# A change to a kernel

A Trainium2 kernel in raw Bass. Each change is traced through the code before it is run; then its result is given, and at the end why.

## The inputs

From the reference program:

~~~python
D_MODEL = 2048
BATCH = 1
SEQ = 256
DEPTH = 2
N_MIXERS = 2
N_HEADS = 16
HEAD_DIM = D_MODEL // N_HEADS
D_FF = 4 * D_MODEL
CONV_WIDTH = 3
Q_BLOCK = 128
N_ATTN_LAYERS = (DEPTH + 1) // 2
N_CONV_LAYERS = DEPTH // 2
N_MOD = 6
DEEPNORM_ALPHA = (2.0 * DEPTH) ** 0.25
DEEPNORM_BETA = (8.0 * DEPTH) ** -0.25
LN_EPS = 1e-5
MOD_INIT_SCALE = 0.1
kernel_name = "hybrid_stickbreak_shortconv_deepnorm_adaln"
_drawn_inputs = setup_inputs
def setup_inputs(seed: int = 0) -> dict:
    key = jax.random.key(seed)
    ks = jax.random.split(key, 20)
    d, f = D_MODEL, D_FF
    nrm = jax.random.normal
    x = nrm(ks[0], (BATCH, SEQ, d), jnp.float32)
    c = nrm(ks[1], (BATCH, d), jnp.float32)
    mod_w = nrm(ks[2], (DEPTH, d, N_MOD * d), jnp.float32) * (d ** -0.5) * MOD_INIT_SCALE
    mod_b = nrm(ks[3], (DEPTH, N_MOD * d), jnp.float32) * 0.01
    ln_g = 1.0 + 0.02 * nrm(ks[4], (DEPTH, 2, d), jnp.float32)
    ln_b = 0.02 * nrm(ks[5], (DEPTH, 2, d), jnp.float32)
    v_col_scale = jnp.concatenate([jnp.ones((2 * d,), jnp.float32),
                                   jnp.full((d,), DEEPNORM_BETA, jnp.float32)])
    attn_w_qkv = nrm(ks[6], (N_ATTN_LAYERS, d, 3 * d), jnp.float32) * (d ** -0.5) * v_col_scale
    attn_w_o = nrm(ks[7], (N_ATTN_LAYERS, d, d), jnp.float32) * (d ** -0.5) * DEEPNORM_BETA
    conv_w_in = nrm(ks[8], (N_CONV_LAYERS, d, 3 * d), jnp.float32) * (d ** -0.5)
    conv_w = nrm(ks[9], (N_CONV_LAYERS, CONV_WIDTH, d), jnp.float32) * (CONV_WIDTH ** -0.5)
    conv_b = nrm(ks[10], (N_CONV_LAYERS, d), jnp.float32) * 0.01
    conv_w_out = nrm(ks[11], (N_CONV_LAYERS, d, d), jnp.float32) * (d ** -0.5) * DEEPNORM_BETA
    mlp_w1 = nrm(ks[12], (DEPTH, d, f), jnp.float32) * (d ** -0.5) * DEEPNORM_BETA
    mlp_b1 = nrm(ks[13], (DEPTH, f), jnp.float32) * 0.01
    mlp_w2 = nrm(ks[14], (DEPTH, f, d), jnp.float32) * (f ** -0.5) * DEEPNORM_BETA
    mlp_b2 = nrm(ks[15], (DEPTH, d), jnp.float32) * 0.01
    return {"x": x, "c": c, "mod_w": mod_w, "mod_b": mod_b, "ln_g": ln_g, "ln_b": ln_b,
            "attn_w_qkv": attn_w_qkv, "attn_w_o": attn_w_o,
            "conv_w_in": conv_w_in, "conv_w": conv_w, "conv_b": conv_b, "conv_w_out": conv_w_out,
            "mlp_w1": mlp_w1, "mlp_b1": mlp_b1, "mlp_w2": mlp_w2, "mlp_b2": mlp_b2}
def setup_inputs(seed=0):
    import zlib
    import numpy as np
    out = dict(_drawn_inputs(seed))
    spreads = {}
    factors = {'mod_b': 5.646, 'conv_b': 8.0, 'mlp_b1': 8.0, 'mlp_b2': 5.372}
    for name, (base, spread) in spreads.items():
        noise = np.random.default_rng([zlib.crc32(name.encode()), seed]).standard_normal(out[name].shape)
        drawn = base * np.exp(spread * noise) if base else spread * noise
        out[name] = __import__('jax').numpy.asarray(drawn.astype(out[name].dtype))
    for name, factor in factors.items():
        out[name] = (out[name] * factor).astype(out[name].dtype)
    return out
~~~

## The kernel

This version passes the check below. Parts that the changes do not touch are left out, as marked.

~~~python
from contextlib import ExitStack
import numpy as np
import concourse.bass as bass
from concourse import mybir
F32 = mybir.dt.float32
F32R = mybir.dt.float32r
ALU = mybir.AluOpType
ACT = mybir.ActivationFunctionType
P = 128
CREDIT_RAW = 8
CREDIT_SPLIT = 4
CREDIT_BANKS = 2
# ... lines 13 to 15 left out
def build_trunk(nc, x, c, mod_w, mod_b, ln_g, ln_b, attn_w_qkv, attn_w_o,
                conv_w_in, conv_w, conv_b, conv_w_out, mlp_w1, mlp_b1, mlp_w2, mlp_b2, out):
    _, T, D = x.shape
    DEPTH = mod_w.shape[0]
    FF = mlp_w1.shape[2]
    KT = D // P
    TT = T // P
    HEADS = KT
    GC = 512
    GT = GC // P
    NCH = 8
# ... lines 27 to 29 left out
    SLOTS = 4
# ... lines 31 to 36 left out
    assert DEPTH == 2 and T == 2 * P and KT == 16 and conv_w.shape[1] == 3
    W_O = 3 * NG
    W_MLP = [W_O + NG, 0]
# ... lines 40 to 43 left out
    W_TAIL = [W_O, W_CIN - NG, W_COUT, W_END - NG]
# ... lines 45 to 53 left out
    LEADING = 6
    VISITS = ([(0, g, (0,)) for g in range(LEADING)] + [(0, g, (1,)) for g in range(LEADING)]
              + [(0, g, (0, 1)) for g in range(LEADING, QKV)]
# ... lines 57 to 59 left out
    N_VISITS = len(VISITS)
    QC = QKV * PART_CH
    BANK0 = N_VISITS - W_O
    def goes_on(v):
        return LEADING <= v < 2 * LEADING or QKV + LEADING <= v < N_VISITS
    MODT = UNITS * KT
    RING = 5
    WIDE = 2 * GC
# ... lines 68 to 87 left out
    def gates_split(b):
        return sum(is_gate(i) for i in range(b + 1))
    def reduced(b):
        return sum(not is_gate(i) for i in range(2, b + 1))
    def mods_written(b):
        return 2 * STARTS + sum(not is_gate(i) for i in range(STARTS, b + 1))
    def chained(i):
        if i < START_TILES:
            return i // PAIRS * PART_OPS + 2 * (i % PAIRS + 1)
        return 2 * PART_OPS + i - START_TILES + 1
    def tile_loaded(i):
        return 16 * sum(2 if s < START_TILES else 1 for s in range(i % RING, i + 1, RING))
    def block_chained(b):
        return PART_OPS * (b + 1) if b < 2 else chained(KT * b - 1)
    AHEAD = 4
    N_O, N_HEADS, N_MLP0 = W_O * NCH, W_O * NCH + SLOTS, W_MLP[0] * NCH
    FIRST_STEP = LEADING
    TILES_FIRST = START_TILES
# ... lines 106 to 111 stand in the diff
    TWO_TILES = (10, 13, 16, 18, 30, 36, 42, 48, 54, 60, 66, 71, 76, 81, 86, 90)
    NO_TILES = (19, 20, 21, 22, 23)
    def start_tile(n):
        return PAIRS + (n - 1) * PAIRS // (LEADING - 1)
    def tiles_early(n):
        if n < N_O:
            return 0 if n <= FIRST_STEP or n in NO_TILES else 2 if n in TWO_TILES else 1
        return int(n < N_HEADS + 20)
    TURN_BEHIND = {5: (0,), 6: (1,), 7: (2, 3)}
    H_HIGH_ORDER = [(0, 0), (0, 1), (0, 2), (1, 0), (1, 1), (0, 3), (1, 2), (1, 3)]
    H_LOW_ORDER = [(0, 0), (0, 1), (1, 0), (0, 2), (1, 1), (0, 3), (1, 2), (1, 3)]
    def h_highs(n, t, q):
        return n * TT * NG + H_HIGH_ORDER.index((t, q)) + 1
    def h_lows(n, t, q):
        return n * TT * NG + H_LOW_ORDER.index((t, q)) + 1
    TILES_OF = [tiles_early(n) for n in range(N_MLP0)]
    done = TILES_FIRST + N_HEAD_TILES + sum(TILES_OF)
    for n0, n1, unit in ((N_MLP0 + 8, W_TAIL[1] * NCH + 20, UNITS + SHIFT_F),
                         (W_CIN * NCH + 8, W_COUT * NCH + 20, UNITS + SCALE_F),
                         (W_MLP[1] * NCH + 12, W_MLP[1] * NCH + 160, UNITS + GATE_F)):
        first, last, free = done, block_of(unit) * KT, 0
        TILES_OF += [0] * (n0 - len(TILES_OF))
        while done < last:
            n, now = len(TILES_OF), 0
            wanted = first + (n - n0 + 1) * (last - first) / (n1 - n0)
            while n >= free and done + now < min(wanted, last) and now < 2:
                now += 1
                if (done + now) % KT == 0:
                    b = (done + now) // KT
# ... lines 141 to 143 left out
            done += now
# ... lines 145 to 156 left out
    ctx = ExitStack()
    with ctx:
        def sb(name, shape, dt=F32):
            return ctx.enter_context(nc.sbuf_tensor(name, shape, dt))
        def sem(name):
            return ctx.enter_context(nc.semaphore(name))
        with ExitStack() as early:
            q_t = early.enter_context(nc.sbuf_tensor("q_t", [P, KT, T], F32))
            k_t = early.enter_context(nc.sbuf_tensor("k_t", [P, KT, T], F32))
            v_tok = early.enter_context(nc.sbuf_tensor("v_tok", [P, TT, D], F32))
            early.enter_context(nc.sbuf_tensor("under_res", [P, TT, D], F32))
        with ExitStack() as early:
            early.enter_context(nc.sbuf_tensor("under_hid", [P, 2, KT, T], F32R))
            spare_high = early.enter_context(nc.sbuf_tensor("spare_high", [P, SPARES, CK, GC], F32R))
            spare_low = early.enter_context(nc.sbuf_tensor("spare_low", [P, SPARES, CK, GC], F32R))
        hid_high = sb("hid_high", [P, KT, T], F32R)
        hid_low = sb("hid_low", [P, KT, T], F32R)
        y = sb("y", [P, KT, T])
        res = sb("res", [P, TT, D])
        h_high = sb("h_high", [P, KT, T], F32R)
        h_low = sb("h_low", [P, KT, T], F32R)
        raw = sb("raw", [P, NCH, CK, GC])
        w_high = sb("w_high", [P, SLOTS, CK, GC], F32R)
        w_low = sb("w_low", [P, SLOTS, CK, GC], F32R)
        mod_raw = sb("mod_raw", [P, RING, WIDE])
# ... lines 182 to 187 stand in the diff
        soft = [sig_rows[:, i * ZC:(i + 1) * ZC] for i in range(2)]
        sp = [sig_rows[:, (2 + i) * ZC:(3 + i) * ZC] for i in range(3)]
        gate_high = sb("gate_high", [P, WIDE], F32R)
        with ExitStack() as before_heads:
            gate_low = before_heads.enter_context(nc.sbuf_tensor("gate_low", [P, WIDE], F32R))
        probs = sb("probs", [P, 3, ZC])
        vrow = sig_rows[:, 0:5 * P].rearrange("p (b n) -> p b n", b=5)
        vec = sb("vec", [P, V_ALL])
        mod = sb("mod", [P, DEPTH * MODT])
        cond = sb("cond", [P, 2, KT])
        coef = sb("coef", [P, LNS - 1, 3, KT])
        coef0 = sb("coef0", [P, KT])
# ... lines 200 to 206 stand in the diff
        roots = sb("roots", [P, TT, 3])
# ... lines 208 to 214 stand in the diff
        def turned_sums(b):
            return bank[4], bank[1 if b == HEADS_BLOCK else 7]
        c_ps = bank[5][:, 0:KT]
        def start_ps(v):
            return bank[2 * (v % 2)], bank[2 * (v % 2) + 1]
        def x_in_ps(k):
            return bank[5 + k % GT // 2][:, T * (k % 2):T * (k % 2 + 1)]
        def h0_pieces(b):
            if b == 0:
                return [(slice(k, k + 1), stage[:, 0, k:k + 1]) for k in range(GT // 2)]
            return [(start_tiles(b), stage[:, 0, GT // 2:GT] if b == 1 else stage[:, (b - 1) % 2])]
# ... lines 226 to 231 stand in the diff
        x_in = sem("x_in")
        gate_in = sem("gate_in")
        rows_in = sem("rows_in")
        y_in = sem("y_in")
        consts = sem("consts")
        raw_in = [sem(f"raw_in{j}") for j in range(NCH)]
        mod_in = [sem(f"mod_in{r}") for r in range(RING)]
        raw_used = sem("raw_used")
        high_done = sem("high_done")
        chunk_mult = sem("chunk_mult")
        banks_free = sem("banks_free")
        parts_out = sem("parts_out")
        post_done = sem("post_done")
        rows_done = sem("rows_done")
        half_mult = sem("half_mult")
        rows_turned = sem("rows_turned")
        pads = sem("pads")
        hidden_high = sem("hidden_high")
        squared = sem("squared")
        mod_chain = sem("mod_chain")
        gate_upper = sem("gate_upper")
        gate_split = sem("gate_split")
        mod_sums = sem("mod_sums")
        mod_reduced = sem("mod_reduced")
        mod_done = sem("mod_done")
        gate_done = sem("gate_done")
        turned = sem("turned")
        turned_out = sem("turned_out")
        cond_act = sem("cond_act")
        cond_dve = sem("cond_dve")
        coefs = sem("coefs")
        h_act = sem("h_act")
# ... lines 264 to 271 stand in the diff
        ln_tmp = sem("ln_tmp")
        ln_res = sem("ln_res")
        ln_stat = sem("ln_stat")
        ln_chain = sem("ln_chain")
        root_act = sem("root_act")
        xn_done = sem("xn_done")
        xn_turned = sem("xn_turned")
        x_free = sem("x_free")
        h_high_done = sem("h_high_done")
        h_done = sem("h_done")
        res_done = sem("res_done")
        pre_tmp = sem("pre_tmp")
        out_mean = sem("out_mean")
        out_done = sem("out_done")
        out_dma = sem("out_dma")
        qkv_rows = attn_w_qkv[0].rearrange("(k p) n -> p k n", p=P)
        wo_rows = attn_w_o[0].rearrange("(k p) n -> p k n", p=P)
        cin_rows = conv_w_in[0].rearrange("(k p) n -> p k n", p=P)
# ... lines 290 to 295 left out
        g_row, b_row = flat(q_t[:, KT // 2:KT, :]), flat(k_t[:, KT // 2:KT, :])
# ... lines 297 to 336 left out
        block = ctx.enter_context(nc.Block())
        @block.sync
        def _(sp_):
            mod_units = mod_rows[0].rearrange("p k (u n) -> p k u n", n=D)
            def weights(w):
                if w < W_MLP[0]:
                    return wo_rows, 0, (w - W_O) * GC
# ... lines 344 to 353 left out
            def load_chunk(n):
                if n < N_O:
# ... lines 356 to 365 left out
            def load_tiles(i0, i1):
                for i in range(i0, i1):
# ... lines 368 to 376 left out
                    elif b < QUARTERS:
# ... lines 378 to 388 left out
            for n in range(1, LEADING):
                load_tiles(start_tile(n), start_tile(n + 1))
                load_chunk(n)
            load_tiles(start_tile(LEADING), START_TILES)
# ... lines 393 to 395 left out
                    sp_.dma_start(res[:, :, GC:D], x_rows[:, :, GC:D]).then_inc(x_in, 16)
                m = n - 1 if n < QC - 1 else n - AHEAD
                if FIRST_STEP <= m and (n < QC - 1 or n >= QC - 2 + AHEAD):
                    load_tiles(TILE_AT[m], TILE_AT[m] + TILES_OF[m])
            heads0 = TILE_AT[N_HEADS] - N_HEAD_TILES
            for i in range(AHEAD):
                load_chunk(N_HEADS + AHEAD + i)
                load_tiles(heads0 + i * N_HEAD_TILES // AHEAD, heads0 + (i + 1) * N_HEAD_TILES // AHEAD)
            load_tiles(TILE_AT[N_HEADS], TILE_AT[N_HEADS + AHEAD])
            for n in range(N_HEADS + 2 * AHEAD, N_CHUNKS):
                load_chunk(n)
                load_tiles(TILE_AT[n - AHEAD], TILE_AT[n - AHEAD + 1])
            o_rows = out[0].rearrange("(t p) d -> p t d", p=P)
            for t in range(TT):
                for q in range(NG):
                    sp_.wait_ge(out_done, NG * t + q + 1)
                    sp_.dma_start(o_rows[:, t, cols(q)], res[:, t, cols(q)]).then_inc(out_dma, 16)
            sp_.wait_ge(out_dma, 16 * NG * TT)
# ... lines 414 to 438 stand in the diff
                ins.then_inc(coefs, 1)
                pool.wait_ge(coefs, n_coef[0])
            def coefficients(n):
                half = n % 2
                g = vec[:, V_LNG + n * KT:V_LNG + (n + 1) * KT]
                b = vec[:, V_LNB + n * KT:V_LNB + (n + 1) * KT]
                k = coef[:, n]
                nl = (n + 1) // 2
                sh = nl * MODT + (SHIFT_M if half else SHIFT_F) * KT
                sc = sh + KT
                step(pool.tensor_scalar(k[:, SC1], mod[:, sc:sc + KT], 1.0, 1.0, ALU.add, ALU.mult))
                step(pool.tensor_tensor(k[:, A_], k[:, SC1], g, ALU.mult))
                step(pool.tensor_tensor(k[:, B_], k[:, SC1], b, ALU.mult))
                step(pool.tensor_tensor(k[:, B_], k[:, B_], mod[:, sh:sh + KT], ALU.add))
            need = [SCALE_F, UNITS + SCALE_M, UNITS + SCALE_F]
            for n in range(LNS - 1):
                pool.wait_ge(mod_done, mods_written(block_of(need[n])))
                coefficients(n)
# ... lines 457 to 461 left out
        def _(act):
# ... lines 463 to 477 left out
            act.nop().then_inc(banks_free, CREDIT_BANKS)
            act.wait_ge(c_turned, 1)
            act.activation(cond[:, 0, :], c_ps, ACT.Exp, scale=-1.0).then_inc(cond_act, 1)
            act.wait_ge(turned, 5)
            act.activation(vec[:, 0:V_CW], bank[7][:, 0:V_CW], ACT.Copy).then_inc(turned_out, 1)
            act.activation(vec[:, V_CW:V_ALL], bank[6][:, 0:V_ALL - V_CW], ACT.Copy).then_inc(turned_out, 1)
# ... lines 484 to 493 left out
            def load_later(n, g):
                if g == 1:
                    load_gate(n + 1)
                elif n % 2 == 0 and g > 1:
                    load_y(n // 2, g - 2)
            def high(n):
                if n in GATE_AT:
                    b = GATE_AT[n]
                    act.wait_ge(mod_chain, block_chained(b))
                    if gates_split(b) > 1:
                        act.wait_ge(mod_sums, previous_gate(b) + 1)
                    act.activation(gate_high[:, :], mod_acc[:, b % 2, :], ACT.Copy).then_inc(gate_upper, 1)
                act.wait_ge(raw_in[n % NCH], n // NCH * 16 + 16)
                act.wait_ge(chunk_mult, free_after(n) + 1 + CREDIT_SPLIT)
                act.activation(chunk_slots(n)[0], raw[:, n % NCH], ACT.Copy).then_inc(high_done, 1)
            def highs(w, late=None, first=SLOTS):
                for j in range(first, NCH):
                    high(w * NCH + j)
                    if late and j == SLOTS:
                        late()
                for j in range(SLOTS):
                    high((w + 1) * NCH + j)
                act.wait_ge(chunk_mult, w * NCH + (CREDIT_SPLIT + NCH))
            def soft_log(s):
                e = soft[s % 2]
                act.wait_ge(att_z, s + 1)
                if s >= 2:
                    act.wait_ge(att_sp, s - 1)
                act.activation(e, z_ps[s % 4][:, 0:ZC], ACT.Abs).then_inc(att_act, 1)
                act.wait_ge(att_act, 2 * s + 1)
                act.activation(e, e, ACT.Exp, scale=-1.0).then_inc(att_act, 1)
                act.wait_ge(att_act, 2 * s + 2)
                act.activation(e, e, ACT.Ln, bias=1.0).then_inc(att_l, 1)
            def visit_banks(v):
                r, g, _ = VISITS[v]
                if g >= QK:
                    rows = v_tok[:, :, cols(g - QK)]
                    return [(start_ps(v)[t][:, :], rows[:, t, :]) for t in range(TT)]
                rows = flat((q_t, k_t)[g // NG][:, g % NG * GT:(g % NG + 1) * GT, :])
                return [(start_ps(v)[b][:, :], rows[:, b * 2 * T:(b + 1) * 2 * T]) for b in range(2)]
            def take_out(v):
                act.wait_ge(chunk_mult, LAST_CHUNK[v] + 1 + CREDIT_SPLIT)
                r, g, _ = VISITS[v]
                for src, dst in visit_banks(v):
                    ins = act.activation(dst, src, ACT.Copy,
                                         scale=ZSCALE if r == QUARTERS - 1 and g < NG else 1.0)
                ins.then_inc(parts_out if goes_on(v + 2) else banks_free, 1)
            def put_back(v):
                act.wait_ge(parts_out, sum(goes_on(u) for u in range(2, v + 1)))
                for dst, src in visit_banks(v):
                    ins = act.activation(dst, src, ACT.Copy)
                ins.then_inc(banks_free, 1)
            def make_h0(b):
                act.wait_ge(cond_dve, b + 4)
                act.wait_ge(turned, 5 + max(b, 1))
                for ks, rows in h0_pieces(b):
                    for t in range(ks.start, ks.stop):
                        act.activation(rows[:, t - ks.start, :], x_in_ps(t), ACT.Identity,
                                       scale=coef0[:, t:t + 1], bias=mod[:, t:t + 1]).then_inc(h_act, 1)
                    act.wait_ge(h_act, ks.stop)
                    act.activation(h_high[:, ks, :], rows, ACT.Copy).then_inc(h0_high, 1)
            visit_at = {n + SLOTS: v for v, n in LAST_CHUNK.items()}
# ... lines 556 to 566 stand in the diff
                    if goes_on(v + 2):
                        put_back(v + 2)
                if n == LEADING + 2:
                    make_h0(1)
                high(n)
                if n % QC == QC - 1 and n // QC + 1 < QUARTERS:
                    make_h0(n // QC + 2)
                if n == QC:
                    load_gate(0)
            def empty(par, dst):
                act.activation(dst(0), bank[2 * par][:, :], ACT.Copy)
                act.activation(dst(1), bank[2 * par + 1][:, :], ACT.Copy).then_inc(banks_free, 1)
            def copy_rows(par, dst):
                act.activation(dst[:, 0, :], bank[2 * par][:, :], ACT.Copy)
                act.activation(dst[:, 1, :], bank[2 * par + 1][:, :], ACT.Copy).then_inc(rows_done, 1)
# ... lines 582 to 595 stand in the diff
                output_high(o)
            def make_h(n, t, q):
                i = (n * TT + t) * NG + q
                act.wait_ge(xn_turned, i + 1)
                if t:
                    act.wait_ge(h_done, h_lows(n, 0, q))
                elif n:
                    act.wait_ge(h_done, h_lows(n - 1, 1, q))
                for m in range(GT):
                    k = q * GT + m
                    ins = act.activation(turned_h(q)[:, m, :], x_ps[i % NG][:, m * P:(m + 1) * P], ACT.Identity,
                                         scale=coef[:, n, A_, k:k + 1], bias=coef[:, n, B_, k:k + 1])
                ins.then_inc(x_free, 1)
            def make_h_high(n, t, q):
                act.wait_ge(x_free, (n * TT + t) * NG + q + 1)
                act.activation(h_high[:, q * GT:(q + 1) * GT, toks(t)], turned_h(q), ACT.Copy).then_inc(h_high_done, 1)
            def make_both(n, t, q):
                make_h(n, t, q)
                make_h_high(n, t, q)
            def root(n, t):
# ... lines 616 to 620 left out
                act.activation(r, r, ACT.Exp, scale=-0.5).then_inc(root_act, 1)
# ... lines 622 to 659 left out
            def turned_hidden(layer, f, g):
# ... lines 661 to 664 left out
                for m in range(GT):
                    at = f * KT + g * GT + b1 + m
                    ins = act.activation(feat[:, m, :], bank[2 * (g % 2) + m // 2][:, T * (m % 2):T * (m % 2 + 1)],
                                         ACT.Relu, bias=vec[:, at:at + 1])
                ins.then_inc(banks_free, 1)
                act.wait_ge(banks_free, w + BANK0 + CREDIT_BANKS + 1)
# ... lines 671 to 704 left out
        def _(dve):
# ... lines 706 to 714 left out
            def add_tiles(i0, i1):
                for i in range(i0, i1):
# ... lines 717 to 719 left out
                    if b == 0:
                        part, pair = divmod(i, PAIRS)
                        sums = [mod_acc[:, part, 0:GC], mod_acc[:, part, GC:WIDE]]
                        for a in range(2):
                            k = 2 * pair + a
                            if pair == 0:
                                dve.tensor_scalar(sums[a], rows[:, a * GC:(a + 1) * GC], cond[:, 1, k:k + 1], None,
                                                  ALU.mult).then_inc(mod_chain, 1)
                            else:
                                dve.wait_ge(mod_chain, chained(i - 1) - 1 + a)
                                dve.scalar_tensor_tensor(out=sums[a], in0=rows[:, a * GC:(a + 1) * GC],
                                                         scalar=cond[:, 1, k:k + 1], in1=sums[a],
                                                         op0=ALU.mult, op1=ALU.add).then_inc(mod_chain, 1)
                        if pair == PAIRS - 1:
                            dve.wait_ge(mod_chain, chained(i))
                            dve.tensor_tensor(sums[0], sums[0], sums[1], ALU.add).then_inc(mod_chain, 1)
# ... lines 736 to 743 left out
            def write_block(b):
                dve.wait_ge(mod_sums, b + 1)
                if not is_gate(b) and b > 1:
                    for i, ps in enumerate(turned_sums(b)):
                        dve.tensor_reduce(sums[:, i * GT:(i + 1) * GT], ps[:, :].rearrange("p (m n) -> p m n", m=GT),
                                          mybir.AxisListType.X, ALU.add).then_inc(mod_reduced, 1)
                    dve.wait_ge(mod_reduced, 2 * reduced(b))
                if b < STARTS:
# ... lines 752 to 754 left out
                    for part, unit in ((0, SHIFT_M), (1, SCALE_M)):
                        t = unit * KT + ks.start
                        dve.tensor_tensor(mod[:, t:t + n], (sums if b > 1 else mod_ps)[:, n * part:n * (part + 1)],
# ... lines 758 to 770 left out
                dve.tensor_tensor(mod[:, t:t + WT], sums[:, 0:WT], vec[:, V_MODB + t:V_MODB + t + WT],
# ... lines 772 to 782 left out
            def step(n):
                low(n)
                if n in GATE_AT:
                    b = GATE_AT[n]
                    dve.wait_ge(gate_upper, gates_split(b))
                    dve.tensor_tensor(gate_low[:, :], mod_acc[:, b % 2, :], gate_high[:, :].bitcast(F32), ALU.subtract
                                      ).then_inc(gate_split, 1)
                if n in WRITE_AFTER:
                    write_block(WRITE_AFTER[n])
                add_tiles(TILE_AT[n], TILE_AT[n] + TILES_OF[n])
                if n % QC == QC - 1 and n // QC + 1 < QUARTERS:
                    low_h0(n // QC + 2)
            def steps(w, between=None, late=None, late_at=SLOTS, each=None, first=SLOTS):
                for j in range(first, SLOTS + NCH):
                    if between and j == NCH:
                        between()
                    step(w * NCH + j)
                    if late and j == late_at:
                        late()
                    if each:
                        each(j - SLOTS)
            add_tiles(0, PAIRS)
            write_block(0)
            low(0)
            low_h0(0)
            for n in range(1, LEADING):
                add_tiles(start_tile(n), start_tile(n + 1))
                low(n)
            add_tiles(start_tile(LEADING), START_TILES)
            step(LEADING)
# ... lines 813 to 832 stand in the diff
                    softplus(s)
                if s == HEADS_WRITE:
                    write_block(HEADS_BLOCK)
                add_tiles(head_tile, head_tile + HEAD_TILES.get(s, 0))
                head_tile += HEAD_TILES.get(s, 0)
                o = s - 4
                if o < 0:
                    continue
                dve.wait_ge(att_hi, o + 1)
                dve.tensor_tensor(h_low[:, o, :], o_ps[o % 2], h_high[:, o, :].bitcast(F32),
                                  ALU.subtract).then_inc(att_lo, 1)
            def take(n, g, t):
                w = W_TAIL[n] + g
                if g == NG - 1 and t == 0:
                    dve.wait_ge(half_mult, n + 1)
                else:
                    dve.wait_ge(chunk_mult, w * NCH + CREDIT_SPLIT + NCH)
                dve.wait_ge(gate_done, 2 * HALVES * (n + 1))
                ins = dve.scalar_tensor_tensor(out=scaled[:, t, :], in0=gate_row[:, cols(g)], scalar=1.0,
                                               in1=bank[2 * (g % 2) + t][:, :], op0=ALU.add, op1=ALU.mult)
# ... lines 853 to 855 left out
                else:
                    ins.then_inc(banks_free, 1)
                    dve.wait_ge(banks_free, BANK0 + CREDIT_BANKS + w + 1)
# ... lines 859 to 908 left out
            def tail(n, before=None):
# ... lines 910 to 913 left out
                for j in range(SLOTS, NCH):
                    step(last + j)
# ... lines 916 to 922 left out
                step(after)
# ... lines 924 to 926 left out
                step(after + 1)
                step(after + 2)
# ... lines 929 to 935 left out
                step(after + 3)
# ... lines 937 to 939 left out
                step(after + 4)
                low_h(n, 0, 3)
                low_h(n, 1, 2)
                step(after + 5)
                step(after + 6)
                low_h(n, 1, 3)
                step(after + 7)
# ... lines 947 to 971 left out
            def down_group(layer, f, g):
# ... lines 973 to 976 left out
                for t in range(TT):
                    yt = y_tok[:, t, cols(g)]
                    ins = dve.tensor_tensor(yt, yt, bank[2 * (g % 2) + t][:, :], ALU.add)
                ins.then_inc(banks_free, 1)
# ... lines 981 to 989 left out
            def turned_conv(i):
# ... lines 991 to 993 left out
                dve.wait_ge(banks_free, w + BANK0 + CREDIT_BANKS + 1)
# ... lines 995 to 1007 left out
                dve.tensor_tensor(gated[:, :, 2:T + 2], feat, y[:, g * GT:(g + 1) * GT, :], ALU.mult
                                  ).then_inc(conv_step, 1)
                steps_ = 1 + 2 * GT
                for tap in (2, 1, 0):
                    for m in range(GT):
# ... lines 1013 to 1015 left out
                        src = gated[:, m, tap:tap + T]
# ... lines 1017 to 1047 left out
        def _(pe):
            pe.nop().then_inc(chunk_mult, CREDIT_SPLIT)
            pe.wait_ge(consts, 5)
# ... lines 1051 to 1055 left out
            for b, n in enumerate(rows):
                dst = bank[7 if b < 3 else 6]
                pe.transpose(dst[:, at[b]:at[b] + n], vrow[0:n, b, :], ident[0:n, 0:n]).then_inc(turned, 1)
# ... lines 1059 to 1070 left out
            def feature_row(dsts, k, wh, wl, first, last):
                for m in range(GT):
                    c = slice(m * P, (m + 1) * P)
                    dst = dsts[m // 2][:, T * (m % 2):T * (m % 2 + 1)]
                    pe.matmul(dst, wh[:, c], h_high[:, k, :], start=first and m % 2 == 0, stop=False,
                              skip_group_check=True)
                    pe.matmul(dst, wh[:, c], h_low[:, k, :], start=False, stop=False, skip_group_check=True)
                    ins = pe.matmul(dst, wl[:, c], h_high[:, k, :], start=False, stop=last,
                                    skip_group_check=True)
                return ins
            def token_row(par, t, k, wh, wl, high, low, first, last):
                dst, c = bank[2 * par + t][:, :], slice(t * P, (t + 1) * P)
                pe.matmul(dst, high[:, k, c], wh, start=first, stop=False, skip_group_check=True)
                pe.matmul(dst, high[:, k, c], wl, start=False, stop=False, skip_group_check=True)
                return pe.matmul(dst, low[:, k, c], wh, start=False, stop=last, skip_group_check=True)
            def turn(u, par, rows):
                pe.wait_ge(rows_done, u + 1)
                for m in range(GT):
                    for t in range(TT):
                        at = T * (m % 2) + P * t
                        ins = pe.transpose(bank[2 * par + m // 2][:, at:at + P], rows[:, t, m * P:(m + 1) * P],
                                           ident[:])
                ins.then_inc(rows_turned, 1)
            def sum_mod(b):
                acc = mod_acc[:, b % 2, :]
                if is_gate(b):
                    pe.wait_ge(gate_split, gates_split(b))
                else:
                    pe.wait_ge(mod_chain, block_chained(b))
                if is_gate(b):
                    for i in range(2):
                        pe.matmul(gate_ps[i][:, :], ones[:], gate_high[:, cols(i)], start=True, stop=False)
                        ins = pe.matmul(gate_ps[i][:, :], ones[:], gate_low[:, cols(i)], start=False, stop=True)
                elif b > 1:
                    for t in range(WT):
                        dst = turned_sums(b)[t // GT][:, t % GT * P:(t % GT + 1) * P]
                        ins = pe.transpose(dst, acc[:, t * P:(t + 1) * P], ident[:])
                else:
                    for t in range(WT // 2):
                        ins = pe.matmul(mod_ps[:, t:t + 1], acc[:, t * P:(t + 1) * P], ones[:, 0:1].bitcast(F32),
                                        start=True, stop=True)
                ins.then_inc(mod_sums, 1)
# ... lines 1113 to 1131 stand in the diff
                if jj == jjs[0]:
                    pe.wait_ge(banks_free, v + 1)
                pe.wait_ge(raw_used, CREDIT_RAW + n + 1)
                wh, wl = w_high[:, n % SLOTS], w_low[:, n % SLOTS]
                for kk in range(CK):
                    k = CK * jj + kk
                    pe.wait_ge(h0_done, k + 1 if r == 0 and jj == 0 else H0_PIECES[r + 1])
                    begins, ends = r == 0 and k == 0, k == GT - 1
                    if g < QK:
                        ins = feature_row(start_ps(v), r * GT + k, wh[:, kk, :], wl[:, kk, :], begins, ends)
                    else:
                        for t in range(TT):
                            ins = token_row(v % 2, t, r * GT + k, wh[:, kk, :], wl[:, kk, :], h_high, h_low,
                                            begins, ends)
                ins.then_inc(chunk_mult, 1)
                if n == LEADING - 2:
                    sum_mod(1)
# ... lines 1149 to 1158 stand in the diff
                for kk in range(CK):
                    for t in tiles:
                        k = CK * j + kk
                        ins = token_row(par, t, k, wh[:, kk, :], wl[:, kk, :], high, low, k == 0, k == KT - 1)
                return ins
            def group(w, par, high, low, ready=None, hook=None, hook_at=TURN_AFTER):
                pe.wait_ge(banks_free, w + BANK0 + 1)
                for j in range(NCH):
                    if ready:
                        ready(j)
                    chunk(w, par, j, range(TT), high, low).then_inc(chunk_mult, 1)
                    if hook and j == hook_at:
                        hook()
                    sum_after(w * NCH + j)
            def last_group(n, par, high, low, ready=None):
                w = W_TAIL[n] + NG - 1
                pe.wait_ge(banks_free, w + BANK0 + 1)
                alone = 0 if w == END else NCH - HELD
# ... lines 1177 to 1194 left out
                    if i >= NG:
                        pe.wait_ge(x_free, i - NG + 1)
                    for m in range(GT):
                        at = (q * GT + m) * P
                        ins = pe.transpose(x_ps[i % NG][:, m * P:(m + 1) * P], res[:, t, at:at + P], ident[:])
                    ins.then_inc(xn_turned, 1)
            def first_group(n):
                w = W_TAIL[n] + NG
                pe.wait_ge(banks_free, w + BANK0 + 1)
                for t in range(TT):
                    for j in range(SLOTS):
                        pe.wait_ge(h_done, h_lows(n, t, j * CK // GT))
                        ins = chunk(w, 0, j, (t,), h_high, h_low)
                        if t:
                            ins.then_inc(chunk_mult, 1)
                        elif j == SLOTS - 2:
                            turn_xn(n, 1, range(NG))
                for j in range(SLOTS, NCH):
# ... lines 1213 to 1244 stand in the diff
            def o_ready(j):
                pe.wait_ge(att_lo, CK * (j + 1))
            def o_ready_first(j):
                if j in (1, 2):
                    heads(STEPS - 3 + j)
                o_ready(j)
            def tail(n, high, low, ready, first_ready, before=None):
                w0 = W_TAIL[n]
                for g in range(NG - 1):
                    group(w0 + g, g % 2, high, low, ready if g else first_ready, None if g else before)
                last_group(n, (NG - 1) % 2, high, low, ready)
                if n < LNS - 1:
                    first_group(n)
            def mlp(layer):
                w0, s0, u0 = W_MLP[layer], S_MLP[layer], U_MLP[layer]
                for f in range(FC):
                    wf, sf, uf = w0 + f * (2 * NG), s0 + f * NG, u0 + f * NG
                    for g in range(NG):
# ... lines 1263 to 1297 left out
~~~

## The check

Each version is built for the chip and then run in the instruction-level simulator with its race detector on. The run must end, and the outputs must be finite and agree with the reference within bounds. A version can fail by a data race, a semaphore race, a deadlock, NaN or inf, wrong values, a read of memory that it has not written, or a refusal by the build. The simulator fills memory that was never written with NaN and refuses most reads of bytes that still belong to an earlier tile.

## Change 1, to the kernel above

~~~diff
--- before.py
+++ after.py
@@ -106,6 +106,9 @@
     X_LOAD, X_TURN = 9, 14
     HEAD_TILES = {s: 1 for s in range(3, 16)} | {16: 2, 17: 2, 18: 2, 19: 1}
     N_HEAD_TILES = sum(HEAD_TILES.values())
+    SCORES_AT = {N_O - 10: 0, N_O - 7: 1, N_O - 2: 2}
+    SOFT_AT = {N_O - 5: 0, N_O - 1: 1, N_O + SLOTS - 1: 2}
+    SOFTPLUS_AT = {N_O - 3: 0, N_O: 1, N_O + SLOTS - 1: 2}
     HEADS_BLOCK, HEADS_SUM, HEADS_WRITE = 8, 12, 14
     SUMS_AFTER = {18: 2, 38: 3, 52: 4, 69: 5, 82: 6, 92: 7, N_HEADS + 3: 9, N_HEADS + 20: 10}
     WRITE_AFTER = {20: 2, 42: 3, 56: 4, 73: 5, 86: 6, 96: 7, N_HEADS + 7: 9, N_HEADS + 26: 10}
@@ -182,6 +185,8 @@
         mod_acc = sb("mod_acc", [P, 2, WIDE])
         gate_row = sb("gate_row", [P, D])
         stage = sb("stage", [P, 2, GT, T])
+        with ExitStack() as before_tails:
+            masked = before_tails.enter_context(nc.sbuf_tensor("masked", [P, P], F32R))
         gated = sb("gated", [P, GT, T + 2])
         ZC = T + P
         sig_rows = stage[:, :, :, :].rearrange("p a g t -> p (a g t)")
@@ -200,7 +205,7 @@
         ident = sb("ident", [P, P])
         ones = sb("ones", [P, P], F32R)
         neg_ones = sb("neg_ones", [P, P])
-        neg_tri = sb("neg_tri", [P, P])
+        neg_tri = sb("neg_tri", [P, P], F32R)
         stats = sb("stats", [P, TT, NG, 6])
         sums = sb("sums", [P, WT])
         moments = sb("moments", [P, TT, 2])
@@ -208,7 +213,7 @@
         SC1, A_, B_ = range(3)
         bank = [ctx.enter_context(nc.psum_tensor(f"bank{i}", [P, 512], F32)) for i in range(8)]
         mod_ps = bank[4]
-        z_ps = [bank[5], bank[0], bank[6], bank[7]]
+        z_ps = [bank[5], bank[6], bank[7], bank[1]]
         o_ps = [bank[2][:, 0:T], bank[3][:, 0:T]]
         x_ps = [bank[5], bank[6], bank[7], bank[4]]
         gate_ps = [bank[4], bank[7]]
@@ -226,6 +231,7 @@
         H0_PIECES = [sum(len(h0_pieces(i)) for i in range(b + 1)) for b in range(STARTS)]
         LEAD = 3
         STEPS = HEADS + 3
+        MASK = 2.0 ** 100
         c_in = sem("c_in")
         c_turned = sem("c_turned")
         small_in = sem("small_in")
@@ -264,8 +270,8 @@
         h0_high = sem("h0_high")
         h0_done = sem("h0_done")
         att_z, att_act, att_l = sem("att_z"), sem("att_act"), sem("att_l")
-        att_sp, att_spm, att_cum = sem("att_sp"), sem("att_spm"), sem("att_cum")
-        att_a, att_am, att_o = sem("att_a"), sem("att_am"), sem("att_o")
+        att_sp, att_cum = sem("att_sp"), sem("att_cum")
+        att_a, att_o = sem("att_a"), sem("att_o")
         att_hi, att_lo = sem("att_hi"), sem("att_lo")
         conv_step = sem("conv_step")
         conv_c = sem("conv_c")
@@ -414,25 +420,18 @@
         @block.gpsimd
         def _(pool):
             pool.memset(ident[:], 0.0).then_inc(consts, 1)
-            pool.memset(neg_tri[:], -1.0).then_inc(consts, 1)
+            pool.memset(neg_tri[:].bitcast(F32), -1.0).then_inc(consts, 1)
             pool.memset(neg_ones[:], -1.0).then_inc(consts, 1)
             pool.memset(ones[:].bitcast(F32), 1.0).then_inc(consts, 1)
             pool.wait_ge(consts, 4)
             pool.affine_select(out=ident[:], in_=ident[:], compare_op=ALU.not_equal, fill=1.0, base=0,
                                pattern=[[-1, P]], channel_multiplier=1).then_inc(consts, 1)
-            pool.affine_select(out=neg_tri[:], in_=neg_tri[:], compare_op=ALU.is_ge, fill=0.0, base=0,
+            pool.affine_select(out=neg_tri[:], in_=neg_tri[:].bitcast(F32), compare_op=ALU.is_ge, fill=0.0, base=0,
                                pattern=[[-1, P]], channel_multiplier=1).then_inc(consts, 1)
-            def causal(t, done):
-                v = t.rearrange("p (b q) -> p b q", b=3)[:, 0:3:2, :]
-                pool.affine_select(out=v, in_=v, compare_op=ALU.is_gt, fill=0.0, base=0,
-                                   pattern=[[0, 2], [1, P]], channel_multiplier=-1).then_inc(done, 1)
-            for s in range(HEADS + 2):
-                if s < HEADS:
-                    pool.wait_ge(att_sp, s + 1)
-                    causal(sp[s % 3], att_spm)
-                if s >= 2:
-                    pool.wait_ge(att_a, s - 1)
-                    causal(probs[:, (s - 2) % 3, :], att_am)
+            pool.memset(masked[:].bitcast(F32), 0.0).then_inc(consts, 1)
+            pool.wait_ge(consts, 7)
+            pool.affine_select(out=masked[:], in_=masked[:].bitcast(F32), compare_op=ALU.not_equal, fill=MASK, base=0,
+                               pattern=[[-1, P]], channel_multiplier=1).then_inc(consts, 1)
             n_coef = [0]
             def step(ins):
                 n_coef[0] += 1
@@ -556,11 +555,8 @@
             high(0)
             make_h0(0)
             for n in range(1, N_O + SLOTS):
-                if n == N_O:
-                    soft_log(0)
-                elif n == N_O + SLOTS - 1:
-                    for s in range(1, LEAD):
-                        soft_log(s)
+                if n in SOFT_AT:
+                    soft_log(SOFT_AT[n])
                 if n in visit_at:
                     v = visit_at[n]
                     take_out(v)
@@ -582,14 +578,16 @@
             def output_high(o):
                 act.wait_ge(att_o, o + 1)
                 act.activation(h_high[:, o, :], o_ps[o % 2], ACT.Copy).then_inc(att_hi, 1)
-            for s in range(2, HEADS + 2):
-                if LEAD <= s < HEADS:
-                    soft_log(s)
-                a = s - 2
+            def attend(a):
                 act.wait_ge(att_cum, a + 1)
                 if a >= 3:
                     act.wait_ge(att_o, a - 2)
                 act.activation(probs[:, a % 3, :], z_ps[a % 4][:, 0:ZC], ACT.Exp).then_inc(att_a, 1)
+            attend(0)
+            for s in range(LEAD, HEADS + 2):
+                if s < HEADS:
+                    soft_log(s)
+                attend(s - 2)
                 if s >= 4:
                     output_high(s - 4)
             for o in range(HEADS - 2, HEADS):
@@ -813,20 +811,16 @@
             write_block(1)
             step(LEADING + 1)
             low_h0(1)
-            for n in range(LEADING + 2, N_O + 1):
-                step(n)
             def softplus(s):
                 dve.wait_ge(att_l, s + 1)
                 if s >= 3:
                     dve.wait_ge(att_cum, s - 2)
                 dve.scalar_tensor_tensor(out=sp[s % 3], in0=z_ps[s % 4][:, 0:ZC], scalar=0.0,
                                          in1=soft[s % 2], op0=ALU.max, op1=ALU.add).then_inc(att_sp, 1)
-            softplus(0)
-            for n in range(N_O + 1, N_O + SLOTS - 1):
+            for n in range(LEADING + 2, N_O + SLOTS):
                 step(n)
-            for s in range(1, LEAD):
-                softplus(s)
-            step(N_O + SLOTS - 1)
+                if n in SOFTPLUS_AT:
+                    softplus(SOFTPLUS_AT[n])
             head_tile = TILE_AT[N_HEADS] - N_HEAD_TILES
             for s in range(LEAD, STEPS + 1):
                 if s < HEADS:
@@ -1113,19 +1107,36 @@
             def sum_after(n):
                 if n in SUMS_AFTER:
                     sum_mod(SUMS_AFTER[n])
-            pe.wait_ge(consts, 6)
+            pe.wait_ge(consts, 8)
             def scores(s):
                 z = z_ps[s % 4]
                 if s >= 4:
                     pe.wait_ge(att_a, s - 3)
                 pe.matmul(z[:, 0:T], k_t[:, s, 0:P], q_t[:, s, :], start=True, stop=False,
                           skip_group_check=True)
-                pe.matmul(z[:, T:ZC], k_t[:, s, P:T], q_t[:, s, P:T], start=False, stop=True,
+                pe.matmul(z[:, T:ZC], k_t[:, s, P:T], q_t[:, s, P:T], start=False, stop=False,
+                          skip_group_check=True)
+                pe.matmul(z[:, 0:ZC].rearrange("p (b q) -> p b q", b=3)[:, 0:3:2, :], masked[:],
+                          neg_tri[:].unsqueeze(1).broadcast_to([P, 2, P]), start=False, stop=True,
                           skip_group_check=True).then_inc(att_z, 1)
-            def lead_scores():
-                pe.wait_ge(banks_free, BANK0 + CREDIT_BANKS + W_O - 1)
-                for s in range(1, LEAD):
-                    scores(s)
+            def sums(a):
+                z, m = z_ps[a % 4], sp[a % 3]
+                pe.wait_ge(att_sp, a + 1)
+                pe.matmul(z[:, 0:T], neg_tri[:].bitcast(F32), m[:, 0:T], start=False, stop=False, skip_group_check=True)
+                pe.matmul(z[:, P:T], neg_ones[:], m[:, T:ZC], start=False, stop=False, skip_group_check=True)
+                pe.matmul(z[:, T:ZC], neg_tri[:].bitcast(F32), m[:, T:ZC], start=False, stop=True,
+                          skip_group_check=True).then_inc(att_cum, 1)
+            def output(o):
+                dst = o_ps[o % 2]
+                if o == 0:
+                    pe.wait_ge(banks_free, BANK0 + CREDIT_BANKS + W_O)
+                pe.wait_ge(att_a, o + 1)
+                if o >= 2:
+                    pe.wait_ge(att_lo, o - 1)
+                pe.matmul(dst, v_tok[:, 0, o * P:(o + 1) * P], probs[:, o % 3, 0:T],
+                          start=True, stop=False, skip_group_check=True)
+                pe.matmul(dst[:, P:T], v_tok[:, 1, o * P:(o + 1) * P], probs[:, o % 3, T:ZC],
+                          start=False, stop=True, skip_group_check=True).then_inc(att_o, 1)
             sum_mod(0)
             for n, (v, jj) in enumerate(CHUNKS):
                 r, g, jjs = VISITS[v]
@@ -1149,10 +1160,12 @@
                 sum_after(n)
                 if n % QC == X_TURN and n // QC + 1 < QUARTERS:
                     turn_x(n // QC + 1)
-                if n == N_O - 5:
-                    scores(0)
-                elif n == N_O - 2:
-                    lead_scores()
+                if n in SCORES_AT:
+                    if SCORES_AT[n] == LEAD - 1:
+                        pe.wait_ge(mod_reduced, 2 * reduced(HEADS_BLOCK - 1))
+                    scores(SCORES_AT[n])
+            sums(0)
+            pe.wait_ge(banks_free, BANK0 + CREDIT_BANKS + W_O - 1)
             def chunk(w, par, j, tiles, high, low):
                 pe.wait_ge(raw_used, w * NCH + CREDIT_RAW + j + 1)
                 wh, wl = chunk_slots(w * NCH + j)
@@ -1213,32 +1226,13 @@
                     pe.wait_ge(h_done, h_lows(n, 1, j * CK // GT))
                     chunk(w, 0, j, range(TT), h_high, h_low).then_inc(chunk_mult, 1)
                     sum_after(w * NCH + j)
-            def sums(a):
-                z, m = z_ps[a % 4], sp[a % 3]
-                pe.wait_ge(att_spm, a + 1)
-                pe.matmul(z[:, 0:T], neg_tri[:], m[:, 0:T], start=False, stop=False, skip_group_check=True)
-                pe.matmul(z[:, P:T], neg_ones[:], m[:, T:ZC], start=False, stop=False, skip_group_check=True)
-                pe.matmul(z[:, T:ZC], neg_tri[:], m[:, T:ZC], start=False, stop=True,
-                          skip_group_check=True).then_inc(att_cum, 1)
-            def output(o):
-                dst = o_ps[o % 2]
-                if o == 0:
-                    pe.wait_ge(banks_free, BANK0 + CREDIT_BANKS + W_O)
-                pe.wait_ge(att_am, o + 1)
-                if o >= 2:
-                    pe.wait_ge(att_lo, o - 1)
-                pe.matmul(dst, v_tok[:, 0, o * P:(o + 1) * P], probs[:, o % 3, 0:T],
-                          start=True, stop=False, skip_group_check=True)
-                pe.matmul(dst[:, P:T], v_tok[:, 1, o * P:(o + 1) * P], probs[:, o % 3, T:ZC],
-                          start=False, stop=True, skip_group_check=True).then_inc(att_o, 1)
             def heads(s):
-                if LEAD <= s < HEADS:
+                if s < HEADS:
                     scores(s)
-                if 2 <= s < HEADS + 2:
+                if s < HEADS + 2:
                     sums(s - 2)
-                if s >= 3:
-                    output(s - 3)
-            for s in range(2, STEPS - 2):
+                output(s - 3)
+            for s in range(LEAD, STEPS - 2):
                 heads(s)
                 if s == HEADS_SUM:
                     sum_mod(HEADS_BLOCK)
~~~

### Trace

1. The diff, in order.
- Constants: `SCORES_AT`, `SOFT_AT` and `SOFTPLUS_AT` place heads 0 to 2 among chunks 86 to 99.
- SBUF: `masked` [P,P] F32R is opened in its own `ExitStack`, so `gated` may take the same bytes. `neg_tri` becomes F32R.
- PSUM: `z_ps` goes from banks 5,0,6,7 to banks 5,6,7,1.
- `MASK` is 2^100. Semaphores `att_spm` and `att_am` go.
- Pool: `causal` goes, and `masked` is built, giving two more `consts` increments.
- ACT: `SOFT_AT` is used, and `attend` is factored out.
- DVE: `SOFTPLUS_AT` is used.
- PE: `consts` 8, a third matmul in `scores`, `sums`/`output` moved, `sums(0)` issued early, and a `mod_reduced` wait before `scores(2)`.
- PE: `heads` now starts at `LEAD` = 3.

2. Does the additive mask equal the old one? `neg_tri` keeps -1 where p - i >= 0, else 0. `masked` is 2^100 on its diagonal. The product is therefore -2^100 where key >= query. The old `causal` kept q - p > 0 and zeroed the rest, which is the same set in blocks 0 and 2. At a masked place Abs gives 2^100, Exp gives 0 and Ln(1) gives 0. The softplus is then max(z,0)+0 = 0, and the last Exp gives 0. The values are finite.

3. Are the operands and flags sound? Both inputs of the new matmul are F32R. Output and moving shapes are [P,2,P], 256 columns inside one bank. The first matmul has `start=True`, which clears the bank's bits. The second finds clear bits and overwrites, and the third adds to columns 0:128 and 256:384. That agrees with the Trainium skill's PSUM page. The Trainium skill does not say whether Pool `affine_select` may write F32R. Nothing printed makes it illegal.

4. Constants: memsets give 4, two selects give 6, the new memset gives 7 and the last select gives 8. Pool waits for 7 before selecting `masked`, and PE waits for 8. `gated`, which may overlay `masked`, is first used in the tails, after the heads' PE work. Closed by `pe.wait_ge(consts, 8)`.

5. Do the early steps deadlock? `W_O` = 12 and `NCH` = 8 give `N_O` = 96.
- PE issues `scores(0)` after chunk 86, `scores(1)` after 89 and `scores(2)` after 94.
- ACT takes soft logs at 91, 95 and 99. DVE takes softplus after steps 93, 96 and 99.
- Before `scores(2)` PE waits for `mod_reduced`, which DVE reaches in `write_block(7)` at step 96. That step needs slot 96 % 4, freed by chunk 92, and chunk 94 has already incremented `chunk_mult`.
- `softplus(1)` comes after `write_block(7)` and needs only `scores(1)`.

No cycle appears in the printed lines. Whether block 7 is a gate is in omitted lines.

6. Is bank 1 free for `scores(3)`? The PE wait for `BANK0 + CREDIT_BANKS + W_O - 1` is N_VISITS + 1. With two credits this covers all visits but the last. Visits alternate banks 0/1 and 2/3, so with an even count the last is on 2/3. The handover from QKV is covered.

7. Who else uses bank 1 during the heads? `turned_sums(b)` is unchanged: `bank[4], bank[1 if b == HEADS_BLOCK else 7]`. `HEADS_BLOCK` is 8 and its sum is issued after `heads(12)`. Under the old `z_ps` bank 1 was idle. Now `z_ps[3]` is bank 1 and holds heads 3, 7, 11 and 15.
- `heads(11)` issues `scores(11)` into bank 1. `heads(12)` does `scores(12)`, `sums(10)` and `output(9)`.
- `sum_mod(8)` then transposes four 128-column pieces over all of bank 1.
- `sums(11)` comes only in `heads(13)`, so it no longer adds to head 11's scores.

Head 11 is damaged on every schedule.

8. Is that overwrite also a race against readers of head 11? `output(9)` waits `att_a` >= 10. `attend(9)` follows `soft_log(11)` on ACT, whose Abs was already waited for. `output(9)` also waits `att_lo` >= 8, the subtraction for o = 7 at DVE s = 11, after `softplus(11)`. The Trainium skill calls the DVE and ACT queues strict FIFO. These readers are ordered, so this place by itself gives corruption.

9. What about the reader of block 8's sums? DVE runs `write_block(8)` at s = 14, after `softplus(14)`, and `tensor_reduce` reads bank 4 and bank 1.
- Against `sums(11)`: `softplus(14)` waits `att_cum` >= 12, so it is ordered.
- Against `attend(11)`: `att_l` >= 15 follows `soft_log(14)`, which follows `attend(11)`, so it is ordered.
- Against `scores(15)`, which writes bank 1 with `start=True` in `heads(15)`: its wait is `att_a` >= s - 3 = 12. Earlier, in `heads(14)`, `sums(12)` waits `att_sp` >= 13 and `output(11)` waits `att_lo` >= 10, which is o = 9 at DVE s = 13.

None of these reaches DVE's s = 14 reduction. In the other direction, that reduction waits for `att_l` 15, `att_cum` 12 and `mod_sums` 9. None of these follows `scores(15)`. The write and the read of bank 1 are unordered. Both engines touch the same bank and quadrants, which the PSUM page treats as a collision.

10. Does another wait order it indirectly? `sum_mod(8)` waits `mod_chain` for tile 127. Tiles before the heads number 16 + 100 + 4 = 120 if `TILE_AT` counts as `done` does, so tile 127 falls at DVE s = 10, far too early. `mod_reduced` is awaited by PE only before `scores(2)`, for block 7. Nothing printed between `sum_mod(8)` and `scores(15)` waits for block 8's reduction.

11. The end of the heads. `for s in range(LEAD, STEPS - 2)` ends at s = 16. `heads(17)` and `heads(18)` run from `o_ready_first` at j = 1 and 2 of the first output group, par 0, on banks 0 and 1.
- Chunk j = 0 writes bank 1 with `start=True` before `sums(15)`, whose `z_ps[3]` is bank 1. Head 15 is overwritten too.
- After `sums(15)` increments `att_cum`, chunk j = 1 writes bank 1 while ACT's `attend(15)` may be reading it. The `att_a` >= 16 wait comes only in `output(15)`, inside `heads(18)`.

This is a second unordered PE write against a read. With bank 7 as `z_ps[3]` neither conflict existed.

12. Weighing. The mask arithmetic, constant counts and early waits hold. Moving `z_ps[3]` to bank 1 collides with `turned_sums(HEADS_BLOCK)` and with the first output group. Values are corrupted from `sum_mod(8)` on, but that shows only in the output comparison. The missing order between `scores(15)` and the s = 14 reduction is met during the run, and the chunk 1 against `attend(15)` pair follows it. The forecast is a data race on PSUM bank 1, with wrong values as the alternative.

Verdict before the run: it fails with a data race (chance of passing: 3 in 100).

### Result

The version failed with a data race.

~~~text
PsumBankConflict: PSUM bank conflict (core 0): DVE READ(bank1) and the earlier PE WRITE(bank1) both use PSUM bank 1, partitions 0-31, and nothing orders them: the earlier instruction is PE instruction #2125 and engine DVE is only synchronized with PE instructions through #2117.
Prior Instruction I-12400 :  PE Matmult out=[dt.float32@bank1_set:[[512, 128], [256, 2], [1, 128]]] in=[dt.float32r@neg_tri_set:[[128, 128], [0, 2], [1, 128]], dt.float32r@masked_set:[[128, 128], [1, 128]]] start_tensor_calc=False stop_tensor_calc=True tile_size=(128, 128) tile_position=(0, 0)  update:S[att_z]++1
Current Instruction I-6822 : DVE TensorReduce out=[dt.float32@sums_set+4:[[8, 128], [1, 4]]] in=[dt.float32@bank1_set:[[512, 128], [128, 4], [1, 128]]] op=AluOpType.add axis=AxisListType.X  update:S[mod_reduced]++1
~~~

## Trying a fix

Step 9: PE #2125 is the mask matmul of `scores(15)`; DVE's `TensorReduce` belongs to `write_block(8)`. #2117 ends `scores(14)`; `sums(12)`, `output(11)` and `scores(15)` add eight. Repair must also cover steps 7 and 11: `z_ps[3]` on bank 4, block 8 on banks 0 and 1.

~~~diff
--- before.py
+++ after.py
@@ -214,10 +214,10 @@
         bank = [ctx.enter_context(nc.psum_tensor(f"bank{i}", [P, 512], F32)) for i in range(8)]
         mod_ps = bank[4]
-        z_ps = [bank[5], bank[6], bank[7], bank[1]]
+        z_ps = [bank[5], bank[6], bank[7], bank[4]]
         o_ps = [bank[2][:, 0:T], bank[3][:, 0:T]]
         x_ps = [bank[5], bank[6], bank[7], bank[4]]
         gate_ps = [bank[4], bank[7]]
         def turned_sums(b):
-            return bank[4], bank[1 if b == HEADS_BLOCK else 7]
+            return (bank[0], bank[1]) if b == HEADS_BLOCK else (bank[4], bank[7])
         c_ps = bank[5][:, 0:KT]
         def start_ps(v):
~~~

Heads hold banks 4 to 7, outputs 2 and 3, block 8 banks 0 and 1. The `mod_reduced` wait frees bank 4 before `scores(3)`. `output(13)` waits `att_lo` 12, after `write_block(8)`, so the first output group follows the reduction. Block 9 reuses bank 4 only after `output(15)` waited `att_a` 16. The risk is a hidden later fault, such as `gated` over `masked` in left-out lines; success is likely. Chance of passing: 86 in 100.

The patched version passed the check.

The pass confirms the patch in the simulator; it was not run on a chip. It cures the fault: heads and block 8 share no bank, and no wait is added. The mask, the early heads and the rotation over four banks stay. That the `mod_reduced` wait frees bank 4 before `scores(3)` rests on block 7 being no gate, which left-out lines decide. No run tested either changed line alone.

## Why change 1 failed

The deciding rule comes from the message and the PSUM page: two engines on one bank and quadrant must be ordered. Before the change nothing in `z_ps` was `bank[1]`, so the heads never met block 8's sums there, and head 15 was on bank 7, apart from the first output group. On a chip the overlap could raise `PSUM_COLLISION`. Even without overlap, the code's PE order destroys head 11's scores (the result reports no values).

The trace in hindsight. The forecast was right, by the right cause. Steps 7 and 9 decided it, and both hold. Step 10's 120 tiles recount as 16 + 100 + 4, and 128 are reached at s = 10, but the first 16 rests on a left-out constant. Step 6's even visit count and step 5's gate doubt also rest on left-out lines. The message settles the missing order. Step 11's second clash was not reached by the failing run; the patched version does not have it, since head 15 sits on bank 4. The failing version was built, and its run got as far as the masked matmul of `scores(15)`, which reads `masked` and `neg_tri` as float32r. The doubt in step 3 about Pool writing F32R is therefore settled for the build and the simulator, not for a chip.

To carry over. When a rotating set of PSUM banks is renumbered, list every other user of each new bank over the same span, helper functions with a special case included. For each pair, find what orders the accesses of different engines to the same quadrants, whichever comes first. Check also, on one engine too, that neither user writes over data in the bank that the other still needs.
